# A change to a kernel

A Trainium2 kernel in raw Bass. Each change is traced through the code before it is run; then its result is given, and at the end why.

## The inputs

From the reference program:

~~~python
D_MODEL = 1024
BATCH = 1
SEQ = 1024
DEPTH = 1
DEC_BATCH = 8
DEC_SEQ = 4
PAST_LEN = 1024
PAGE_SIZE = 128
ATT_HEADS = 8
ATT_HEAD_DIM = 64
ATT_QK_W = ATT_HEADS * 2 * ATT_HEAD_DIM
ATT_V_W = ATT_HEADS * 2 * ATT_HEAD_DIM
Q_BLOCK = 128
S5_CH = 16
S5_WIDTH = D_MODEL
S5_GROUPS = S5_WIDTH // S5_CH
S5_STATE = 64
IN_COLS = 2 * ATT_QK_W + ATT_V_W + S5_WIDTH + 2 * D_MODEL
IN_SPLITS = (ATT_QK_W,
             2 * ATT_QK_W,
             2 * ATT_QK_W + ATT_V_W,
             2 * ATT_QK_W + ATT_V_W + S5_WIDTH,
             2 * ATT_QK_W + ATT_V_W + S5_WIDTH + D_MODEL)
PEER_HEADS = 8
PEER_KEY_DIM = 256
PEER_N_KEYS = 128
PEER_N_EXPERTS = PEER_N_KEYS * PEER_N_KEYS
PEER_TOPK = 16
PEER_BLOCK = 128
RMS_EPS = 1e-6
kernel_name = "hybrid_diffattn_s5_peer_step"
~~~

The reference program's inputs, by name, type and shape:

~~~text
x_prompt: float32 [1, 1024, 1024]
x_sample: float32 [8, 4, 1024]
cache_k: float32 [1, 80, 128, 8, 128]
cache_v: float32 [1, 80, 128, 8, 128]
state_s5_re: float32 [1, 8, 64, 64]
state_s5_im: float32 [1, 8, 64, 64]
page_table: int32 [8, 8]
norm_mix_g: float32 [1, 1024]
w_in: float32 [1, 1024, 6144]
lambda_q1: float32 [1, 64]
lambda_k1: float32 [1, 64]
lambda_q2: float32 [1, 64]
lambda_k2: float32 [1, 64]
subln_g: float32 [1, 128]
s5_a_re: float32 [1, 64, 64]
s5_a_im: float32 [1, 64, 64]
s5_log_step: float32 [1, 64]
s5_b_re: float32 [1, 64, 64, 16]
s5_b_im: float32 [1, 64, 64, 16]
s5_c_re: float32 [1, 64, 16, 64]
s5_c_im: float32 [1, 64, 16, 64]
s5_d: float32 [1, 64, 16]
w_glu: float32 [1, 1024, 1024]
b_glu: float32 [1, 1024]
w_proj_att: float32 [1, 1024, 1024]
w_proj_s5: float32 [1, 1024, 1024]
w_out: float32 [1, 1024, 1024]
norm_ffn_g: float32 [1, 1024]
peer_w_query: float32 [1, 1024, 2048]
peer_sub_keys: float32 [1, 8, 2, 128, 128]
peer_u: float32 [1, 16384, 1024]
peer_v: float32 [1, 16384, 1024]
norm_final_g: float32 [1024]
~~~

## The kernel

This version passes the check below. Parts that the changes do not touch are left out, as marked.

~~~python
from contextlib import ExitStack
import math
import numpy as np
import concourse.bass as bass
from concourse import mybir
F32 = mybir.dt.float32
U32 = mybir.dt.uint32
I32 = mybir.dt.int32
ALU = mybir.AluOpType
ACT = mybir.ActivationFunctionType
AX = mybir.AxisListType
P = 128
D = 1024
KC = D // P
SEQ = 1024
NSEQ, NNEW = 8, 4
NS = NSEQ * NNEW
T = SEQ + NS
TT = SEQ // P
NC3 = 3
CW = T // NC3
H = 8
# ... lines 23 to 27 left out
PAGES = 8
PH, PK, TOPK = 8, 128, 16
# ... lines 30 to 41 left out
def hybrid_step(nc, dr, out):
    root = ExitStack()
    with root:
        started = {n: root.enter_context(nc.semaphore(n)) for n in START_AT_ONE}
        def sem(name):
            return started[name] if name in started else root.enter_context(nc.semaphore(name))
        def sbuf(stack, name, shape, dt=F32):
            return stack.enter_context(nc.sbuf_tensor(name, shape, dt))
        ps = root.enter_context(nc.psum_tensor("ps", [P, 8, 512], F32))
        ident = sbuf(root, "ident", [P, P])
# ... lines 52 to 57 left out
        def lay(at, shape, dt=F32):
            n = int(np.prod(shape))
            assert at + n <= ARENA, (at, shape)
            flat = arena[:, at:at + n]
            if dt != F32:
                flat = flat.bitcast(dt)
            names = [f"d{i}" for i in range(len(shape))]
            if len(shape) == 1:
                return flat
            return flat.rearrange(f"p ({' '.join(names)}) -> p {' '.join(names)}",
                                  **{m: s for m, s in zip(names[1:], shape[1:])})
# ... lines 69 to 78 left out
        const_in, lam_in = sem("const_in"), sem("lam_in")
# ... lines 80 to 325 left out
        with nc.Block() as block:
# ... lines 327 to 332 left out
            def _(pe):
                for q in range(G // 8):
                    if q >= 2:
                        pe.wait_ge(k_free, 2 * (q - 1))
                    for j in range(8):
                        gp, par_ = 4 * q + j // 2, j % 2
                        half = slice(64 * par_, 64 * par_ + 64)
# ... lines 340 to 396 left out
        with nc.Block() as block:
            @block.tensor
            def _(pe):
# ... lines 400 to 409 left out
                for gp in range(GP):
# ... lines 411 to 415 left out
                    for par_ in range(2):
                        half = slice(64 * par_, 64 * par_ + 64)
# ... lines 418 to 469 left out
        with nc.Block() as block:
            @block.vector
            def _(dve):
# ... lines 473 to 488 left out
                for dst, src, lam_, how in ((0, 0, 0, ALU.add), (0, 1, 1, ALU.subtract), (1, 0, 1, ALU.add), (1, 1, 0, ALU.add)):
                    dve.wait_ge(rec, m)
                    nc.vector.tensor_tensor(t8, h0[:, src], wide(pw[:, NNEW, lam_, :]), ALU.mult).then_inc(rec, 1)
# ... lines 492 to 504 left out
        with nc.Block() as block:
            @block.tensor
            def _(pe):
                for q in range(G // 16):
                    if q >= 2:
                        pe.wait_ge(y_free, 2 * (q - 1))
                    for j in range(16):
                        g, par_ = 16 * q + j, j % 2
                        half = slice(64 * par_, 64 * par_ + 64)
# ... lines 514 to 520 left out
                for q in range(G // 8):
# ... lines 522 to 524 left out
                    for j in range(8):
                        g, par_ = 8 * q + j, j % 2
                        half = slice(64 * par_, 64 * par_ + 64)
# ... lines 528 to 556 left out
            def _(dve):
                n = N_CARRIED
                for b in range(GP // BG):
# ... lines 560 to 565 left out
                    for k, (r, q) in enumerate(((0, 0), (1, 0), (1, 1), (0, 1))):
# ... lines 567 to 572 left out
                    nc.vector.tensor_tensor(to[0], to[0], late[2], ALU.subtract).then_inc(rec, 1)
                    nc.vector.tensor_tensor(to[1], to[1], late[3], ALU.add).then_inc(rec, 1)
                    n += 4
        NB = TT + 1
# ... lines 577 to 588 stand in the diff
        scr_h2 = nc.dram_tensor("scr_h2", (T, D), F32, kind="Internal").ap()
        scr_s = nc.dram_tensor("scr_s", (NB, P, 2 * PH * PK), F32, kind="Internal").ap()
        scr_o = nc.dram_tensor("scr_o", (NS, D), F32, kind="Internal").ap()
        z_all = scr_z.rearrange("p (c t) -> p c t", c=KC)
        h_all = scr_h.rearrange("p (c t) -> p c t", c=KC)
        AT_Z, AT_S5O, AT_H, AT_MT, AT_WB, AT_GATE = 0, 8448, 11776, 15104, 18432, 21504
        A = 27268
        def take(shape, dt=F32):
            nonlocal A
            at, A = A, A + int(np.prod(shape))
            return lay(at, shape, dt)
        RING, AHEAD, KCH = 8, 6, 15
        HEADS = TT * PH + 2
        SLOTS = HEADS * TOPK
        PAIRS = SLOTS // 2
        HALF = TOPK // 2
# ... lines 605 to 625 left out
        def block_rows(b):
            return (P if b < TT else NS), slice(b * P, b * P + (P if b < TT else NS))
        def head_block(g):
            return min(g // PH, TT)
        def chunk_of(b):
            return [c for c, (lo, hi) in enumerate(CHUNKS) if lo <= b < hi][0]
        def first_pair(b):
            return b * PH * HALF
        def end_pair(b):
            return first_pair(b + 1) if b < TT else PAIRS
        def on_pe(p):
            return p >= PAIRS_FRONT
        v_before_pe = [sum(2 for p in range(n) if on_pe(p)) for n in range(PAIRS + 1)]
        v_before_dve = [2 * n - v_before_pe[n] for n in range(PAIRS + 1)]
        pe_blocks = [b for b in range(NB) if v_before_pe[end_pair(b)] > v_before_pe[first_pair(b)]]
        def row_freed(s):
            if on_pe(s // 2):
# ... lines 643 to 656 stand in the diff
            return h2_in[b % 2], sum(64 if k == TT else 16 for k in range(b % 2, b + 1, 2))
        def load_scores(pool, g):
            if g >= 4:
                pool.wait_ge(tk_done, g - 3)
            if g < TT * PH:
                pool.dma_start(scores_in[:, g % 4].rearrange("p k n -> p (k n)"),
                               scr_s[g // PH, :, 2 * PK * (g % PH):2 * PK * (g % PH + 1)]).then_inc(sc_in[g % 4], 16)
            else:
                for q in range(P // NS):
                    h = 2 * q + g - TT * PH
                    pool.dma_start(scores_in[q * NS:(q + 1) * NS, g % 4].rearrange("p k n -> p (k n)"),
                                   scr_s[TT, 0:NS, 2 * PK * h:2 * PK * (h + 1)]).then_inc(sc_in[g % 4], 16)
        def load_h2(pool, b):
# ... lines 670 to 673 left out
            else:
                for q in range(P // NS):
                    pool.dma_start(h2r[q * NS:(q + 1) * NS, b % 2, :], scr_h2[SEQ:T, :]).then_inc(h2_in[b % 2], 16)
# ... lines 677 to 691 left out
        def pool_step(pool, p):
            if p == -1:
                pool.dma_start(iota, dr["iota16"]).then_inc(pc_in, 16)
                pool.dma_start(g_fin, dr["g_fin_row"].broadcast_to([P, D])).then_inc(pc_in, 16)
                pool.dma_start(spread, dr["spread"]).then_inc(pc_in, 16)
# ... lines 697 to 768 left out
        def gate_norm(dve, g):
            dve.wait_ge(ex_d, g + 1)
            nc.vector.reciprocal(gsum[:, g % 4:g % 4 + 1], gsum[:, g % 4:g % 4 + 1]).then_inc(gt_v, 1)
# ... lines 772 to 831 left out
        def gate_exp(act, g):
            act.wait_ge(tk_done, g + 1)
            nc.scalar.activation(gates[:, g % 4, :], logit[:, g % 4, :], ACT.Exp,
                                 accum_out=gsum[:, g % 4:g % 4 + 1]).then_inc(ex_d, 1)
        def act_step(act, p):
# ... lines 837 to 840 left out
            if p < PAIRS:
# ... lines 842 to 851 left out
                for q in range(2):
                    last = nc.scalar.activation(wgt[:, k + q:k + q + 1], gates[:, g % 4, 2 * r + q:2 * r + q + 1], ACT.Copy,
                                                scale=act_out[:, p % 2, q:q + 1])
# ... lines 855 to 879 left out
        def pe_step(pe, p):
            if not (0 < p <= PAIRS and on_pe(p - 1)):
                return
            for s in (2 * p - 2, 2 * p - 1):
                g, n = s // TOPK, v_before_pe[s // 2] + s % 2
                b = head_block(g)
                m, at = P if b < TT else NS, pe_blocks.index(b)
# ... lines 887 to 901 left out
        def peer_dve(dve, upto):
            for p in range(done_pairs["dve"], upto):
                dve_step(dve, p)
            done_pairs["dve"] = max(upto, done_pairs["dve"])
        def peer_act(act, upto):
            for p in range(done_pairs["act"], upto):
                act_step(act, p)
            done_pairs["act"] = max(upto, done_pairs["act"])
        def peer_pe(pe, upto):
            for p in range(done_pairs["pe"], upto):
                pe_step(pe, p)
            done_pairs["pe"] = max(upto, done_pairs["pe"])
# ... lines 914 to 925 left out
        def share(c, stage, i, n):
            if c == 0:
                return -1
            s = STAGES.index(stage)
            return PAIRS_BEFORE[c] + sum(PAIR_PLAN[c][:s]) + PAIR_PLAN[c][s] * (i + 1) // n
# ... lines 931 to 934 left out
        acc_ready, fa, fv, gl_used, prod, hz_in, z_out, vs_in, v_ready, v_free = (sem(n) for n in names)
        v_out = [sem(f"v_out{k}") for k in range(2)]
        n_fa, n_fv = 0, 0
        def load_tile(sp, m):
            if m < N_TILES:
                if m >= NWB:
                    sp.wait_ge(acc_ready, m - NWB + 1)
                sp.dma_start(wbuf[m % NWB], dr["w_stat"][stream[m]]).then_inc(w_in[m % NWB], 16)
# ... lines 943 to 948 left out
        def chunk_cols(c):
            lo, hi = CHUNKS[c]
            return lo * P, min(hi * P, T)
        def load_hT(sp, c):
            lo, hi = chunk_cols(c)
            sp.dma_start(lay(AT_H, [KC, hi - lo]), h_all[:, :, lo:hi]).then_inc(hz_in, 16)
        def load_zT(sp, c):
            lo, hi = chunk_cols(c)
            sp.dma_start(lay(AT_Z, [KC, hi - lo]), z_all[:, :, lo:hi]).then_inc(hz_in, 16)
# ... lines 958 to 962 left out
        with nc.Block() as block:
            @block.sync
            def _(sp):
# ... lines 966 to 970 left out
                sp.dma_start(subln[:, :], dr["subln"]).then_inc(z_out, 16)
                sp.wait_ge(z_free, 2 * KC + 1)
                lo, hi = chunk_cols(0)
                sp.dma_start(z_all[:, :, hi:T], zT_all[:, :, hi:T]).then_inc(z_out, 16)
                sp.wait_ge(z_out, 32)
                sp.wait_ge(hz_in, 16)
# ... lines 977 to 1003 left out
        def sem_again(name):
            return spent.pop() if spent else sem(name)
        def stage_glu(c):
            lo, hi = chunk_cols(c)
# ... lines 1008 to 1010 left out
            with nc.Block(no_gpsimd_drain=True) as block:
# ... lines 1012 to 1016 left out
                def _(pe):
                    if c:
                        pe.wait_ge(hz_in, 16 + 32 * c)
# ... lines 1020 to 1025 left out
                def _(act):
                    for j in range(KC):
# ... lines 1028 to 1030 left out
                        nc.scalar.activation(gate[:, j % 2, 0:W], ps[:, j % 4, 0:W], ACT.Sigmoid,
                                             bias=b_glu[:, j:j + 1]).then_inc(fa, 1)
# ... lines 1033 to 1040 left out
                def _(pool):
                    peer_pool(pool, share(c, "glu", 0, 1))
        def stage_merge(c, stage, fold):
            lo, hi = chunk_cols(c)
            W, m0, fa0, fv0, pr0 = hi - lo, first_tile(c, stage), n_fa, n_fv, c * KC
# ... lines 1046 to 1048 left out
            with nc.Block(no_gpsimd_drain=True) as block:
                @block.sync
                def _(sp):
                    for j in range(2 * KC):
                        load_tile(sp, m0 + j + NWB)
                        if j in (4, 8):
                            k = j // 8
                            sp.dma_start(slab[:, k].rearrange("p a b -> p (a b)"), dr["w_mov"][slab_no + k]).then_inc(vs_in, 16)
# ... lines 1057 to 1063 stand in the diff
                        if j >= 4 and j % 2:
                            pe.wait_ge(fv, fv0 + j // 2 - 1)
                        stat_tile(pe, m0 + j, j % 4, other if j % 2 else hT, W)
                        if j % 2:
                            peer_pe(pe, share(c, stage, j // 2, KC))
# ... lines 1069 to 1095 left out
        def stage_values(c):
            lo, hi = chunk_cols(c)
            b0, b1 = CHUNKS[c]
            hT, v_slab, vst = lay(AT_H, [KC, hi - lo]), lay(AT_Z, [2, KC, 512]), lay(AT_S5O, [2, D])
            with nc.Block(no_gpsimd_drain=True) as block:
# ... lines 1101 to 1123 left out
                def _(act):
                    for b in range(b0, b1):
# ... lines 1126 to 1128 left out
                        for k in range(2):
                            act.wait_ge(v_ready, 2 * b + k + 1)
                            nc.scalar.activation(vst[0:rows, b % 2, 512 * k:512 * (k + 1)], ps[0:rows, (2 * b + k) % 4, :],
                                                 ACT.Copy).then_inc(v_free, 1)
# ... lines 1133 to 1145 left out
        qs, ks = lay(25600, [H, NS]), lay(25856, [H, NS])
# ... lines 1147 to 1149 left out
        (at_in, ko_ready, ko_free, s_ready, s_masked, m_ready, e_ready, l_ready, p_ready, t_ready, t_free,
         o_ready, o_free, ss_ready, rt_ready, on_ready, oT_ready, oT_free, qs_ready, part) = (sem_again(n) for n in names)
        hist_in, vh_in, ko_out, k_out = ([sem_again(f"{n}{k}") for k in range(2)] for n in ("hist_in", "vh_in", "ko_out", "k_out"))
        n_units = 0
        def stage_attention(c):
            lo, hi = chunk_cols(c)
# ... lines 1156 to 1162 left out
            with nc.Block(no_gpsimd_drain=True) as block:
                @block.sync
                def _(sp):
                    sp.dma_start(causal, dr["causal"]).then_inc(at_in, 16)
                    def head_in(h):
                        if c:
                            sp.dma_start(kslot[:, h % 2, 0:lo], scr_k[h, :, 0:lo]).then_inc(hist_in[h % 2], 16)
# ... lines 1170 to 1172 left out
                    def k_rows_out(h):
# ... lines 1174 to 1176 left out
                        if sampled:
                            sp.dma_start(out["k"][SEQ:T, h * P:(h + 1) * P], ko[0:NS, h % 2, nf, :]).then_inc(ko_out[h % 2], 16)
# ... lines 1179 to 1198 left out
                def _(pe):
# ... lines 1200 to 1214 left out
                    def scores(h, i):
                        u, at = u0 + h * nf + i, b0 + i
                        if i == 0 and c:
                            pe.wait_ge(hist_in[h % 2], 16 * (hist_before + h // 2 + 1))
                        for b in range(2):
                            half = slice(64 * b, 64 * b + 64)
# ... lines 1221 to 1227 left out
                    def head(h):
                        more = h + 1 < H
                        for i in range(nf):
                            u, at = u0 + h * nf + i, b0 + i
# ... lines 1232 to 1270 left out
                def _(act):
# ... lines 1272 to 1282 left out
                    def exps(h, i):
                        u, w = u0 + h * nf + i, (b0 + i + 1) * P
                        for b in range(2):
                            act.wait_ge(m_ready, 2 * u + b + 1)
                            nc.scalar.activation(ex[:, u % 2, b, 0:w], ps[:, 2 * b:2 * b + 2, :].rearrange("p a n -> p (a n)")[:, 0:w],
                                                 ACT.Exp, bias=nmax[:, u % 2, b:b + 1],
                                                 accum_out=lsum[:, u % 2, b:b + 1]).then_inc(e_ready, 1)
                    def head(h):
                        more = h + 1 < H
                        for i in range(nf):
                            u, w = u0 + h * nf + i, (b0 + i + 1) * P
                            act.wait_ge(t_ready, u + 1)
                            nc.scalar.activation(pT[:, 0:b0 + i + 1, :].rearrange("p j n -> p (j n)"),
                                                 ps[:, 4:6, :].rearrange("p a n -> p (a n)")[:, 0:w], ACT.Copy).then_inc(t_free, 1)
# ... lines 1297 to 1308 left out
                        nc.scalar.activation(attT[:, h, 0:nf * P], ps[:, 6, 0:nf * P], ACT.Copy, scale=subln[:, 0:1]).then_inc(oT_free, 1)
# ... lines 1310 to 1315 left out
                def _(dve):
                    def k_in(h):
# ... lines 1318 to 1320 left out
                        nc.vector.tensor_copy(kslot[:, h % 2, lo:hi], ps[:, 7, 0:W]).then_inc(fv, 1)
                    def samples_in(h):
# ... lines 1323 to 1325 left out
                        nc.vector.tensor_copy(ks[:, h, :], kslot[:, h % 2, SEQ:T]).then_inc(qs_ready, 1)
                    def maxima(h, i):
                        u, w = u0 + h * nf + i, (b0 + i + 1) * P
                        for b in range(2):
# ... lines 1330 to 1334 left out
                            nc.vector.tensor_reduce(nmax[:, u % 2, b:b + 1], flat[:, 0:w], AX.X, ALU.max,
                                                    negate=True).then_inc(m_ready, 1)
                    def probabilities(h, i):
# ... lines 1338 to 1340 left out
                        nc.vector.reciprocal(two, two).then_inc(l_ready, 1)
# ... lines 1342 to 1355 left out
                    def head(h):
# ... lines 1357 to 1376 left out
                        nc.vector.reciprocal(ssq[:, 0:nf], ssq[:, 0:nf]).then_inc(rt_ready, 1)
# ... lines 1378 to 1385 left out
                    for h in range(H):
                        head(h)
                @block.gpsimd
                def _(pool):
# ... lines 1390 to 1397 stand in the diff
        causal_new, pick = lay(24800, [NSEQ, NS]), lay(25056, [NS])
# ... lines 1399 to 1415 stand in the diff
                    sp.dma_start(pgs[0:1, :], dr["pages"]).then_inc(pg_in, 16)
                    sp.dma_start(causal_new[0:ROWS].rearrange("p a b -> p (a b)"), dr["causal_new"]).then_inc(dc_in, 16)
                    sp.dma_start(pick[0:ROWS, :], dr["pick"]).then_inc(dc_in, 16)
# ... lines 1419 to 1502 stand in the diff
                        act.wait_ge(on_free, s + 1)
# ... lines 1504 to 1526 stand in the diff
                def _(dve):
                    def probs_in(s):
                        dve.wait_ge(ptn_ready, s + 1)
                        nc.vector.tensor_copy(pTs[:, 0:PAGES, :].rearrange("p a b -> p (a b)"), ps[:, 7, 0:PAGES * NS])
                        nc.vector.tensor_copy(pTs[0:NS, PAGES, :], ps[0:NS, 7, PAGES * NS:(PAGES + 1) * NS]).then_inc(ptn_free, 1)
                    def values_out(s):
                        dve.wait_ge(on_acc, s + 1)
# ... lines 1534 to 1543 stand in the diff
                    dve.wait_ge(dc_in, 64)
                    nl = neg_lam[0:ROWS, 1:2]
                    nc.vector.tensor_scalar(t_s[0:ROWS, :], nl, -1.0, 1.0, ALU.mult, ALU.add).then_inc(sgn_v, 1)
# ... lines 1547 to 1581 stand in the diff
            with nc.Block(no_gpsimd_drain=True) as block:
# ... lines 1583 to 1589 stand in the diff
                    o, q, r = osm[0:NS], osq[0:NS], ss_s[0:NS]
                    s2 = (1.0 - LAM_INIT) ** 2
                    nc.vector.tensor_tensor(q, o, o, ALU.mult).then_inc(n_v, 1)
                    dve.wait_ge(n_v, 1)
                    nc.vector.tensor_reduce(r, q, AX.X, ALU.add).then_inc(n_v, 1)
# ... lines 1595 to 1597 left out
                    nc.vector.reciprocal(r, r).then_inc(n_v, 1)
                    dve.wait_ge(n_v, 4)
                    nc.vector.tensor_tensor(o, o, r.unsqueeze(2).broadcast_to([NS, H, P]), ALU.mult).then_inc(n_v, 1)
                @block.tensor
                def _(pe):
                    pe.wait_ge(n_v, 5)
                    for h in range(H):
# ... lines 1605 to 1607 left out
                def _(act):
# ... lines 1609 to 1611 left out
                    nc.scalar.activation(attT[:, :, hi - lo - NS:hi - lo], ps[:, 0, 0:H * NS].rearrange("p (h t) -> p h t", h=H),
                                         ACT.Copy, scale=subln[:, 0:1]).then_inc(n_a, 1)
        xr, hn = lay(8448, [2, D]), [lay(10496, [D]), lay(11776, [D])]
        hg, g_row, ss6 = lay(12800, [2, D]), lay(21504, [D]), lay(23040, [2])
        AT_H2T = 23072
        names = ("gr_in", "x1_acc", "x1_ready", "g_sq", "g_ms", "g_rt", "g_rc", "g_xn", "g_xT", "g_hT", "hg_ready")
        gr_in, x1_acc, x1_ready, g_sq, g_ms, g_rt, g_rc, g_xn, g_xT, g_hT, hg_ready = (sem_again(n) for n in names)
        xg_in, x1_out, hg_out = ([sem_again(f"{n}{k}") for k in range(2)] for n in ("xg_in", "x1_out", "hg_out"))
        def stage_out(c):
            lo, hi = chunk_cols(c)
            b0, b1 = CHUNKS[c]
            W = hi - lo
            mT, o_slab, h2T = lay(AT_MT, [KC, W]), lay(AT_Z, [2, KC, 512]), lay(AT_H2T, [KC, W])
            with nc.Block(no_gpsimd_drain=True) as block:
# ... lines 1626 to 1631 stand in the diff
                        sp.dma_start(scr_x1[tok, :], xr[0:rows, b % 2, :]).then_inc(x1_out[b % 2], 16)
                        sp.wait_ge(hg_ready, b + 1)
                        sp.dma_start(scr_h2[tok, :], hg[0:rows, b % 2, :]).then_inc(hg_out[b % 2], 16)
                    for b in range(b0, b1):
                        rows, tok = block_rows(b)
                        if b >= b0 + 2:
                            sp.wait_ge(x1_out[b % 2], 16 * (b // 2))
                            sp.wait_ge(g_xn, b - 1)
                        sp.dma_start(xr[0:rows, b % 2, :], dr["x"][tok, :]).then_inc(xg_in[b % 2], 16)
# ... lines 1641 to 1646 stand in the diff
                @block.tensor
                def _(pe):
                    def turn(b):
                        rows, tok = block_rows(b)
# ... lines 1651 to 1653 left out
                        for i in range(KC):
                            last = nc.tensor.transpose(ps[:, 4 + i // 4, (i % 4) * P:(i % 4) * P + rows],
                                                       hn[b % 2][0:rows, i * P:(i + 1) * P], ident[0:rows, 0:rows])
# ... lines 1657 to 1672 left out
                def _(dve):
                    dve.wait_ge(gr_in, 16 * (c + 1))
                    for b in range(b0, b1):
# ... lines 1676 to 1683 left out
                        nc.vector.tensor_scalar(s, s, 1.0 / D, EPS, ALU.mult, ALU.add).then_inc(g_ms, 1)
                        dve.wait_ge(g_rt, b + 1)
                        nc.vector.reciprocal(s, s).then_inc(g_rc, 1)
# ... lines 1687 to 1699 left out
                def _(act):
                    for b in range(b0, b1):
# ... lines 1702 to 1708 left out
                        nc.scalar.activation(hn[k][0:rows, :], x1, ACT.Square, accum_out=s).then_inc(g_sq, 1)
                        act.wait_ge(g_ms, b + 1)
                        nc.scalar.activation(s, s, ACT.Sqrt).then_inc(g_rt, 1)
                        act.wait_ge(g_rc, b + 1)
                        nc.scalar.activation(hn[k][0:rows, :], x1, ACT.Copy, scale=s).then_inc(g_xn, 1)
                        peer_act(act, share(c, "out", b - b0, b1 - b0))
# ... lines 1715 to 1721 stand in the diff
            lo, hi = chunk_cols(c)
            b0, b1 = CHUNKS[c]
            W, m0, fa0, h0_ = hi - lo, first_tile(c, "query"), n_fa, c * PH
            nf = min(b1, TT) - b0
            sampled = b1 == NB
            h2T = lay(AT_H2T, [KC, W])
            out_before = 16 * c * (PH // 2)
            stores = 2 if sampled else 1
# ... lines 1730 to 1736 stand in the diff
                        sp.dma_start(scr_s[b0:b0 + nf, :, cols].rearrange("b p n -> p b n"), stage_s[:, h % 2, 0:nf, :]
                                     ).then_inc(s_out[h % 2], 16)
                        if sampled:
                            sp.dma_start(scr_s[TT, 0:NS, cols], stage_s[0:NS, h % 2, nf, :]).then_inc(s_out[h % 2], 16)
                    for h in range(PH):
                        for k in range(2):
                            load_tile(sp, m0 + 2 * h + k + NWB)
                        if h == 2 and c + 1 < len(CHUNKS):
                            load_zT(sp, c + 1)
                            load_hT(sp, c + 1)
                        if h:
                            scores_out(h - 1)
                    scores_out(PH - 1)
                    for k in range(2):
                        sp.wait_ge(s_out[k], out_before + 16 * stores * (PH // 2))
                @block.tensor
# ... lines 1753 to 1767 stand in the diff
                        stat_tile(pe, m0 + j, j % 4, h2T, W)
                        if j:
                            head_scores((j - 1) // 2, (j - 1) % 2)
                        peer_pe(pe, share(c, "query", j, 2 * PH))
                    head_scores(PH - 1, 1)
                @block.scalar
                def _(act):
                    for j in range(2 * PH):
# ... lines 1776 to 1778 left out
                        nc.scalar.activation(qT[:, j % 2, 0:W], ps[:, j % 4, 0:W], ACT.Copy).then_inc(fa, 1)
                        peer_act(act, share(c, "query", j, 2 * PH))
                @block.vector
                def _(dve):
                    def copy_out(h):
                        at = 4 + 2 * (h % 2)
# ... lines 1785 to 1888 left out
def kernel(**inputs):
# ... lines 1890 to 1893 left out
    dr = {n: nc.dram_tensor("in_" + n, a.shape, mybir.dt.from_np(a.dtype), kind="ExternalInput").ap()
# ... lines 1895 to 1901 left out
    sp = r["out_s5_prompt"].reshape(128, 2, 32)
# ... lines 1903 to 1911 left out
~~~

## The check

Each version is built for the chip and then run in the instruction-level simulator with its race detector on. The run must end, and the outputs must be finite and agree with the reference within bounds. A version can fail by a data race, a semaphore race, a deadlock, NaN or inf, wrong values, a read of memory that it has not written, or a refusal by the build. The simulator fills memory that was never written with NaN and refuses most reads of bytes that still belong to an earlier tile. The race detector takes semaphore waits and drains, with what follows from them, as order. Queue order serves between TensorE's matmuls and transposes, except in the row-tile case below; on another engine it does not order a compute instruction's write after an earlier compute instruction's read, whatever the distance. It also counts as data races, when nothing orders them, two engines on one PSUM bank and 32-partition quadrant, reads included; two matmuls from different row tiles of one tiling mode into one bank and quadrant; and two Pool instructions in which different Q7 cores both read or both write the same 16 partitions, the cores being counted from each operand's start partition. A wait on an engine's compute instruction covers its earlier compute instructions. Most reads of SBUF or PSUM bytes last written under another tensor's name are refused, padding included.

## Change 1, to the kernel above

~~~diff
--- before.py
+++ after.py
@@ -577,12 +577,13 @@
         CHUNKS = ((0, 2), (2, 5), (5, NB))
         STAGES = ("glu", "s5", "v", "att", "dec", "ga", "out", "query")
         PAIR_PLAN = ((0, 0, 0, 0, 0, 0, 0, 0),
-                     (6, 12, 7, 24, 0, 12, 5, 16),
-                     (7, 14, 9, 27, 50, 14, 6, 17))
+                     (7, 14, 9, 27, 0, 14, 7, 18),
+                     (8, 15, 10, 28, 40, 15, 8, 18))
         PAIRS_BEFORE = [0, 0]
         for plan in PAIR_PLAN[1:]:
             PAIRS_BEFORE.append(PAIRS_BEFORE[-1] + sum(plan))
-        PAIRS_FRONT = PAIRS_BEFORE.pop()
+        PAIRS_FRONT = PAIRS_BEFORE[-1]
+        ROWS_AT = [PAIRS_BEFORE[c] + sum(PAIR_PLAN[c][:-1]) for c in range(len(CHUNKS))]
         scr_z = nc.dram_tensor("scr_z", (P, KC * T), F32, kind="Internal").ap()
         scr_k = nc.dram_tensor("scr_k", (H, P, T), F32, kind="Internal").ap()
         scr_x1 = nc.dram_tensor("scr_x1", (T, D), F32, kind="Internal").ap()
@@ -643,14 +644,13 @@
                 return v_pe, v_before_pe[s // 2] + s % 2 + 1
             return v_dve, v_before_dve[s // 2] + s % 2 + 1
         def step_scores(g):
-            return -1 if g < 3 else max(HALF * (g - 3), PAIRS_BEFORE[chunk_of(head_block(g))])
+            return -1 if g < 3 else max(HALF * (g - 3), PAIRS_BEFORE[chunk_of(head_block(g)) + 1])
         def step_h2(b):
-            return -1 if b < 2 else max(first_pair(b - 1) + 2, PAIRS_BEFORE[chunk_of(b)])
+            return -1 if b < 2 else max(first_pair(b - 1) + 2, ROWS_AT[chunk_of(b)])
         def step_x1(b):
-            return -1 if b < 2 else max(first_pair(b - 1) + 12, PAIRS_BEFORE[chunk_of(b)])
-        for c, (lo, hi) in enumerate(CHUNKS[1:], 1):
-            assert PAIRS_BEFORE[c + 1 if c + 1 < len(CHUNKS) else c] >= 0
-            assert PAIRS_BEFORE[c] <= HALF * (PH * lo - 2), (c, PAIRS_BEFORE)
+            return -1 if b < 2 else max(first_pair(b - 1) + 12, ROWS_AT[chunk_of(b)])
+        for g in range(2, HEADS):
+            assert step_scores(g) <= HALF * (g - 2), (g, step_scores(g))
         def score_sem(g):
             return sc_in[g % 4], sum(64 if k >= TT * PH else 16 for k in range(g % 4, g + 1, 4))
         def h2_sem(b):
@@ -1057,7 +1057,7 @@
                 @block.tensor
                 def _(pe):
                     if fold:
-                        pe.wait_ge(hz_in, 16 + 32 * c + 16 * (c == len(CHUNKS) - 1))
+                        pe.wait_ge(hz_in, 16 + 32 * c)
                     for j in range(2 * KC):
                         if j >= 4 and j % 2 == 0:
                             pe.wait_ge(fa, fa0 + j // 2 - 1)
@@ -1390,8 +1390,9 @@
                     peer_pool(pool, share(c, "att", 0, 1))
         NK = SEQ + NS
         ROWS = 2 * H * NNEW
-        kpg, kT = lay(0, [2, D]), lay(2 * D, [2, H, P])
-        vpg = [lay(at, [D]) for at in (11776, 12800, 13824, 4096, 5120, 6144, 7168, 21504)]
+        NKB, NVB = 3, 4
+        kpg, kT = lay(0, [NKB, D]), lay(3 * D, [2, H, P])
+        vpg = [lay(at, [D]) for at in (5120, 6144, 7168, 21504)]
         es, qpad, pTs, o4 = lay(22528, [NK]), lay(23584, [H * (ROWS + 8)]), lay(24160, [PAGES + 1, NS]), lay(24448, [2 * P])
         sgn, c_new, nm_s, l_s, t_s, first_s = (lay(24704 + j, [1]) for j in range(6))
         pgs, ss_s = lay(24712, [NSEQ * PAGES], I32), lay(24776, [H])
@@ -1399,17 +1400,22 @@
         v_new = lay(26112, [D])
         osm, osq = lay(0, [H, P]), lay(D, [H, P])
         n_phys = dr["cache_k"].shape[0]
-        names = ("dc_in", "pg_in", "vp_in", "q_zero", "qp_ready", "kt_ready", "kt_free", "page_used", "sn_ready",
+        N_PAGES = NSEQ * PAGES
+        N_STEPS = N_PAGES + 12
+        def value_step(m):
+            return (m // PAGES + 1) * PAGES + (4, 5, 6, 7, 9, 9, 10, 10)[m % PAGES]
+        names = ("dc_in", "pg_in", "q_zero", "qp_ready", "kt_ready", "kt_free", "page_used", "sn_ready", "v_used",
                  "sn_masked", "mn_ready", "en_ready", "ln_ready", "pn_ready", "ptn_ready", "ptn_free", "on_acc", "on_free",
                  "o_out", "sgn_v", "os_in", "n_v", "n_a", "n_pe")
-        (dc_in, pg_in, vp_in, q_zero, qp_ready, kt_ready, kt_free, page_used, sn_ready, sn_masked, mn_ready, en_ready,
+        (dc_in, pg_in, q_zero, qp_ready, kt_ready, kt_free, page_used, sn_ready, v_used, sn_masked, mn_ready, en_ready,
          ln_ready, pn_ready, ptn_ready, ptn_free, on_acc, on_free, o_out, sgn_v, os_in, n_v, n_a, n_pe) = (sem_again(n) for n in names)
-        kp_in = [sem_again(f"kp_in{k}") for k in range(2)]
+        kp_in = [sem_again(f"kp_in{k}") for k in range(NKB)]
+        vp_in = [sem_again(f"vp_in{k}") for k in range(NVB)]
         flat_s = ps[0:ROWS, 4:7, :].rearrange("p a n -> p (a n)")
         def stage_sample(c):
             lo, hi = chunk_cols(c)
             attT = lay(AT_S5O, [KC, hi - lo])
-            n_all = NSEQ * PAGES
+            n_all = N_STEPS
             with nc.Block(no_gpsimd_drain=True) as block:
                 @block.sync
                 def _(sp):
@@ -1419,84 +1425,85 @@
                     sp.dma_start(first_s[0:ROWS, :], dr["first"]).then_inc(dc_in, 16)
                     sp.dma_start(v_new[0:NS, :], out["v"][SEQ:T, :]).then_inc(dc_in, 16)
                     sp.wait_ge(pg_in, 16)
-                    for s in range(NSEQ):
-                        for p in range(PAGES):
-                            n = s * PAGES + p
-                            if n >= 2:
-                                sp.wait_ge(kt_ready, n - 1)
+                    for t in range(-NKB, N_STEPS):
+                        n = t + NKB
+                        if n < N_PAGES:
+                            if n >= NKB:
+                                sp.wait_ge(kt_ready, n - NKB + 1)
                             page = sp.value_load(pgs[0:1, n:n + 1], min_val=0, max_val=n_phys - 1)
-                            sp.dma_start(kpg[:, p % 2, :], dr["cache_k"][bass.ds(page, 1)].rearrange("a p n -> (a p) n")
-                                         ).then_inc(kp_in[p % 2], 16)
-                            if p == 5:
-                                if s:
-                                    sp.wait_ge(on_acc, s)
-                                for v in range(PAGES):
-                                    page = sp.value_load(pgs[0:1, s * PAGES + v:s * PAGES + v + 1], min_val=0, max_val=n_phys - 1)
-                                    sp.dma_start(vpg[v], dr["cache_v"][bass.ds(page, 1)].rearrange("a p n -> (a p) n")
-                                                 ).then_inc(vp_in, 16)
+                            sp.dma_start(kpg[:, n % NKB, :], dr["cache_k"][bass.ds(page, 1)].rearrange("a p n -> (a p) n")
+                                         ).then_inc(kp_in[n % NKB], 16)
+                        for m in range(N_PAGES):
+                            if t != (value_step(m - NVB) if m >= NVB else value_step(0) - NVB + m):
+                                continue
+                            if m >= NVB:
+                                sp.wait_ge(v_used, m - NVB + 1)
+                            page = sp.value_load(pgs[0:1, m:m + 1], min_val=0, max_val=n_phys - 1)
+                            sp.dma_start(vpg[m % NVB], dr["cache_v"][bass.ds(page, 1)].rearrange("a p n -> (a p) n")
+                                         ).then_inc(vp_in[m % NVB], 16)
                 def out_rows(h):
-                    return slice(32 * (h % 4), 32 * (h % 4) + NNEW), slice((1 + h // 4) * P, (2 + h // 4) * P)
+                    return ps[32 * (h % 4):32 * (h % 4) + NNEW, 6 + h // 4, 384:512]
                 @block.tensor
                 def _(pe):
-                    def page_scores(s, p):
-                        pe.wait_ge(kt_free, s * PAGES + p + 1)
+                    def page_scores(n):
+                        p = n % PAGES
+                        pe.wait_ge(kt_free, n + 1)
                         for h in range(H):
                             last = nc.tensor.matmul(flat_s[:, p * P:(p + 1) * P], qpad[:, h * ROWS:(h + 1) * ROWS],
-                                                    kT[:, p % 2, h, :], start=(h == 0), stop=(h == H - 1))
+                                                    kT[:, n % 2, h, :], start=(h == 0), stop=(h == H - 1), skip_group_check=True)
                         last.then_inc(page_used, 1)
                     def probabilities_back(s):
                         pe.wait_ge(pn_ready, s + 1)
                         if s:
-                            pe.wait_ge(ptn_free, s)
+                            pe.wait_ge(on_free, s)
                         for p in range(PAGES + 1):
                             w = P if p < PAGES else NS
                             last = nc.tensor.matmul(ps[0:w, 7, p * NS:(p + 1) * NS], es[0:ROWS, p * P:p * P + w], pick[0:ROWS, :],
-                                                    start=True, stop=True)
+                                                    start=True, stop=True, skip_group_check=True)
                         last.then_inc(ptn_ready, 1)
-                    def outputs(s):
-                        pe.wait_ge(ptn_free, s + 1)
-                        pe.wait_ge(vp_in, 16 * PAGES * (s + 1))
-                        for half in range(H // 4):
-                            for p in range(PAGES + 1):
-                                for h in range(4 * half, 4 * half + 4):
-                                    rows, cols = out_rows(h)
-                                    k = P if p < PAGES else NS
-                                    values = vpg[p][:, h * P:(h + 1) * P] if p < PAGES else v_new[0:NS, h * P:(h + 1) * P]
-                                    last = nc.tensor.matmul(ps[rows, 6, cols], pTs[0:k, p, NNEW * h:NNEW * (h + 1)], values,
-                                                            start=(p == 0), stop=(p == PAGES), skip_group_check=True)
-                        last.then_inc(on_acc, 1)
-                    def sequence(s):
-                        pe.wait_ge(qp_ready, s + 1)
-                        for p in range(PAGES):
-                            n = s * PAGES + p
-                            pe.wait_ge(kp_in[p % 2], s * 64 + 16 * (p // 2 + 1))
+                    def page_outputs(m):
+                        s, p = m // PAGES, m % PAGES
+                        if p == 0:
+                            pe.wait_ge(ptn_free, s + 1)
+                        pe.wait_ge(vp_in[m % NVB], 16 * (m // NVB + 1))
+                        for h in range(H):
+                            last = nc.tensor.matmul(out_rows(h), pTs[0:P, p, NNEW * h:NNEW * (h + 1)], vpg[m % NVB][:, h * P:(h + 1) * P],
+                                                    start=(p == 0), stop=False, skip_group_check=True)
+                        last.then_inc(v_used, 1)
+                        if p == PAGES - 1:
+                            for h in range(H):
+                                last = nc.tensor.matmul(out_rows(h), pTs[0:NS, PAGES, NNEW * h:NNEW * (h + 1)],
+                                                        v_new[0:NS, h * P:(h + 1) * P], start=False, stop=True, skip_group_check=True)
+                            last.then_inc(on_acc, 1)
+                    pe.wait_ge(dc_in, 64)
+                    for n in range(N_STEPS):
+                        s, p = n // PAGES, n % PAGES
+                        if n < N_PAGES:
+                            if p == 0:
+                                pe.wait_ge(qp_ready, s + 1)
+                            pe.wait_ge(kp_in[n % NKB], 16 * (n // NKB + 1))
                             if n >= 2:
                                 pe.wait_ge(kt_free, n - 1)
                             for h in range(H):
-                                last = nc.tensor.transpose(ps[:, 2 * (p % 2) + h // 4, (h % 4) * P:(h % 4 + 1) * P],
-                                                           kpg[:, p % 2, h * P:(h + 1) * P], ident[:, :])
+                                last = nc.tensor.transpose(ps[:, 2 * (n % 2) + h // 4, (h % 4) * P:(h % 4 + 1) * P],
+                                                           kpg[:, n % NKB, h * P:(h + 1) * P], ident[:, :])
                             last.then_inc(kt_ready, 1)
                             if p == 1 and s:
                                 pe.wait_ge(en_ready, s)
                             if p:
-                                page_scores(s, p - 1)
-                            if p == 2 and s:
-                                probabilities_back(s - 1)
-                            if p == 4 and s:
-                                outputs(s - 1)
-                            peer_pe(pe, share(c, "dec", n, n_all))
-                        page_scores(s, PAGES - 1)
-                        if s:
-                            pe.wait_ge(on_free, s)
-                        for h in range(H):
-                            last = nc.tensor.matmul(flat_s[:, SEQ:NK], qpad[:, h * ROWS:(h + 1) * ROWS], ks[:, h, :],
-                                                    start=(h == 0), stop=(h == H - 1))
-                        last.then_inc(sn_ready, 1)
-                    pe.wait_ge(dc_in, 64)
-                    for s in range(NSEQ):
-                        sequence(s)
-                    probabilities_back(NSEQ - 1)
-                    outputs(NSEQ - 1)
+                                page_scores(n - 1)
+                        for m in range(N_PAGES):
+                            if value_step(m) == n:
+                                page_outputs(m)
+                        if p == 3 and 0 < s <= NSEQ:
+                            probabilities_back(s - 1)
+                        if n < N_PAGES and p == PAGES - 1:
+                            page_scores(n)
+                            for h in range(H):
+                                last = nc.tensor.matmul(flat_s[:, SEQ:NK], qpad[:, h * ROWS:(h + 1) * ROWS], ks[:, h, :],
+                                                        start=(h == 0), stop=(h == H - 1), skip_group_check=True)
+                            last.then_inc(sn_ready, 1)
+                        peer_pe(pe, share(c, "dec", n, n_all))
                 @block.scalar
                 def _(act):
                     def o_store(s):
@@ -1504,23 +1511,24 @@
                         for g in range(4):
                             act.dma_start(scr_o[s * NNEW:(s + 1) * NNEW, :].rearrange("r (b g n) -> r g b n", b=2, g=4)[:, g],
                                           o4[32 * g:32 * g + NNEW, :].rearrange("r (b n) -> r b n", b=2)).then_inc(o_out, 16)
-                    for s in range(NSEQ):
-                        for p in range(PAGES):
-                            n = s * PAGES + p
+                    for n in range(N_STEPS):
+                        s, p = n // PAGES, n % PAGES
+                        if n < N_PAGES:
                             act.wait_ge(kt_ready, n + 1)
                             if n >= 2:
                                 act.wait_ge(page_used, n - 1)
-                            nc.scalar.activation(kT[:, p % 2].rearrange("p h n -> p (h n)"),
-                                                 ps[:, 2 * (p % 2):2 * (p % 2) + 2, :].rearrange("p a n -> p (a n)"),
+                            nc.scalar.activation(kT[:, n % 2].rearrange("p h n -> p (h n)"),
+                                                 ps[:, 2 * (n % 2):2 * (n % 2) + 2, :].rearrange("p a n -> p (a n)"),
                                                  ACT.Copy).then_inc(kt_free, 1)
-                            peer_act(act, share(c, "dec", n, n_all))
-                        act.wait_ge(mn_ready, s + 1)
-                        if s:
-                            act.wait_ge(ptn_ready, s)
-                        nc.scalar.activation(es[0:ROWS, :], flat_s[:, 0:NK], ACT.Exp, bias=nm_s[0:ROWS, :],
-                                             accum_out=l_s[0:ROWS, :]).then_inc(en_ready, 1)
-                        if s:
-                            o_store(s - 1)
+                        if p == 4 and s >= 2:
+                            o_store(s - 2)
+                        peer_act(act, share(c, "dec", n, n_all))
+                        if n < N_PAGES and p == PAGES - 1:
+                            act.wait_ge(mn_ready, s + 1)
+                            if s:
+                                act.wait_ge(ptn_ready, s)
+                            nc.scalar.activation(es[0:ROWS, :], flat_s[:, 0:NK], ACT.Exp, bias=nm_s[0:ROWS, :],
+                                                 accum_out=l_s[0:ROWS, :]).then_inc(en_ready, 1)
                     o_store(NSEQ - 1)
                     act.wait_ge(o_out, 64 * NSEQ)
                 @block.vector
@@ -1534,10 +1542,9 @@
                         if s:
                             dve.wait_ge(o_out, 64 * s)
                         for g in range(4):
-                            last = nc.vector.tensor_copy(o4[32 * g:32 * g + NNEW, :], ps[32 * g:32 * g + NNEW, 6, P:3 * P])
+                            rows = slice(32 * g, 32 * g + NNEW)
+                            last = nc.vector.tensor_copy(o4[rows, :].rearrange("p (a n) -> p a n", a=2), ps[rows, 6:8, 384:512])
                         last.then_inc(on_free, 1)
-                    def scale(s):
-                        nc.vector.tensor_scalar(es[0:ROWS, :], es[0:ROWS, :], c_new[0:ROWS, 0:1], None, ALU.mult).then_inc(pn_ready, 1)
                     diag_q = qpad.rearrange("p (h x) -> p h x", x=ROWS + 2 * NNEW)
                     nc.vector.memset(qpad, 0.0).then_inc(q_zero, 1)
                     dve.wait_ge(q_zero, 1)
@@ -1547,35 +1554,33 @@
                     dve.wait_ge(sgn_v, 1)
                     nc.vector.tensor_scalar(sgn[0:ROWS, :], first_s[0:ROWS, :], t_s[0:ROWS, 0:1], nl, ALU.mult, ALU.add).then_inc(sgn_v, 1)
                     dve.wait_ge(sgn_v, 2)
-                    for s in range(NSEQ):
-                        if s:
-                            dve.wait_ge(sn_ready, s)
-                        for b in range(2):
-                            half = slice(64 * b, 64 * b + 64)
-                            last = nc.vector.tensor_copy(diag_q[half, :, NNEW * b:NNEW * (b + 1)], qs[half, :, s * NNEW:(s + 1) * NNEW])
-                        last.then_inc(qp_ready, 1)
-                        if s:
-                            scale(s - 1)
-                        peer_dve(dve, share(c, "dec", s * PAGES + 1, n_all))
-                        if s:
+                    for n in range(N_STEPS):
+                        s, p = n // PAGES, n % PAGES
+                        if p == 0 and s < NSEQ:
+                            if s:
+                                dve.wait_ge(sn_ready, s)
+                            for b in range(2):
+                                half = slice(64 * b, 64 * b + 64)
+                                last = nc.vector.tensor_copy(diag_q[half, :, NNEW * b:NNEW * (b + 1)], qs[half, :, s * NNEW:(s + 1) * NNEW])
+                            last.then_inc(qp_ready, 1)
+                        if p == 0 and 0 < s <= NSEQ:
+                            dve.wait_ge(en_ready, s)
+                            nc.vector.reciprocal(l_s[0:ROWS, :], l_s[0:ROWS, :]).then_inc(ln_ready, 1)
+                            dve.wait_ge(ln_ready, 2 * s - 1)
+                            nc.vector.tensor_tensor(c_new[0:ROWS, :], l_s[0:ROWS, :], sgn[0:ROWS, :], ALU.mult).then_inc(ln_ready, 1)
+                            dve.wait_ge(ln_ready, 2 * s)
+                            nc.vector.tensor_scalar(es[0:ROWS, :], es[0:ROWS, :], c_new[0:ROWS, 0:1], None, ALU.mult).then_inc(pn_ready, 1)
+                        if p == 3 and 2 <= s:
+                            values_out(s - 2)
+                        if p == 3 and 0 < s <= NSEQ:
                             probs_in(s - 1)
-                        peer_dve(dve, share(c, "dec", s * PAGES + 3, n_all))
-                        if s:
-                            values_out(s - 1)
-                        peer_dve(dve, share(c, "dec", s * PAGES + 7, n_all))
-                        dve.wait_ge(sn_ready, s + 1)
-                        new = flat_s[:, SEQ:NK]
-                        nc.vector.tensor_tensor(new, new, causal_new[0:ROWS, s, :], ALU.add).then_inc(sn_masked, 1)
-                        dve.wait_ge(sn_masked, s + 1)
-                        nc.vector.tensor_reduce(nm_s[0:ROWS, :], flat_s[:, 0:NK], AX.X, ALU.max, negate=True).then_inc(mn_ready, 1)
-                        dve.wait_ge(en_ready, s + 1)
-                        nc.vector.reciprocal(l_s[0:ROWS, :], l_s[0:ROWS, :]).then_inc(ln_ready, 1)
-                        dve.wait_ge(ln_ready, s * 2 + 1)
-                        nc.vector.tensor_tensor(c_new[0:ROWS, :], l_s[0:ROWS, :], sgn[0:ROWS, :], ALU.mult).then_inc(ln_ready, 1)
-                        dve.wait_ge(ln_ready, s * 2 + 2)
-                    scale(NSEQ - 1)
-                    probs_in(NSEQ - 1)
-                    values_out(NSEQ - 1)
+                        peer_dve(dve, share(c, "dec", n, n_all))
+                        if n < N_PAGES and p == PAGES - 1:
+                            dve.wait_ge(sn_ready, s + 1)
+                            new = flat_s[:, SEQ:NK]
+                            nc.vector.tensor_tensor(new, new, causal_new[0:ROWS, s, :], ALU.add).then_inc(sn_masked, 1)
+                            dve.wait_ge(sn_masked, s + 1)
+                            nc.vector.tensor_reduce(nm_s[0:ROWS, :], flat_s[:, 0:NK], AX.X, ALU.max, negate=True).then_inc(mn_ready, 1)
                 @block.gpsimd
                 def _(pool):
                     peer_pool(pool, share(c, "dec", 0, 1))
@@ -1583,7 +1588,6 @@
                 @block.sync
                 def _(sp):
                     sp.dma_start(osm[0:NS].rearrange("p h n -> p (h n)"), scr_o).then_inc(os_in, 16)
-                    load_hT(sp, c)
                 @block.vector
                 def _(dve):
                     dve.wait_ge(os_in, 16)
@@ -1626,6 +1630,7 @@
                 @block.sync
                 def _(sp):
                     sp.dma_start(g_row, dr["g_ffn_row"].broadcast_to([P, D])).then_inc(gr_in, 16)
+                    sp.dma_start(keys_first.rearrange("p m k -> p (m k)"), dr["keys"][:, 0:4 * PK]).then_inc(keys_in, 16)
                     def rows_out(b):
                         rows, tok = block_rows(b)
                         sp.wait_ge(x1_ready, b + 1)
@@ -1641,6 +1646,7 @@
                         if b > b0:
                             rows_out(b - 1)
                     rows_out(b1 - 1)
+                    sp.wait_ge(keys_in, 32 * c + 16)
                     for b in range(b1 - 2, b1):
                         sp.wait_ge(x1_out[b % 2], 16 * (b // 2 + 1))
                         sp.wait_ge(hg_out[b % 2], 16 * (b // 2 + 1))
@@ -1715,7 +1721,8 @@
                 @block.gpsimd
                 def _(pool):
                     peer_pool(pool, share(c, "out", 0, 1))
-        keys, qT, stage_s = lay(8448, [2 * PH, PK]), lay(10496, [2, 416]), lay(4096, [2, 4, 2 * PK])
+        keys_first, keys_rest = lay(22528, [4, PK]), lay(8448, [2 * PH - 4, PK])
+        qT, stage_s = lay(10496, [2, 416]), lay(4096, [2, 4, 2 * PK])
         keys_in, s_acc, s_copied = sem_again("keys_in"), sem_again("s_acc"), sem_again("s_copied")
         s_out = [sem_again(f"s_out{k}") for k in range(2)]
         def stage_queries(c):
@@ -1730,7 +1737,7 @@
             with nc.Block(no_gpsimd_drain=True) as block:
                 @block.sync
                 def _(sp):
-                    sp.dma_start(keys.rearrange("p m k -> p (m k)"), dr["keys"]).then_inc(keys_in, 16)
+                    sp.dma_start(keys_rest.rearrange("p m k -> p (m k)"), dr["keys"][:, 4 * PK:]).then_inc(keys_in, 16)
                     def scores_out(h):
                         sp.wait_ge(s_copied, h0_ + h + 1)
                         cols = slice(2 * PK * h, 2 * PK * (h + 1))
@@ -1753,15 +1760,17 @@
                 def _(pe):
                     def head_scores(h, k):
                         j, at = 2 * h + k, 4 + 2 * (h % 2)
+                        key = keys_first[:, j, :] if j < 4 else keys_rest[:, j - 4, :]
+                        if j == 4:
+                            pe.wait_ge(keys_in, 32 * (c + 1))
                         pe.wait_ge(fa, fa0 + j + 1)
                         if h >= 2 and k == 0:
                             pe.wait_ge(s_copied, h0_ + h - 1)
                         for t in range(b1 - b0):
                             rows = P if t < nf else NS
                             last = nc.tensor.matmul(ps[0:rows, at + t // 2, (t % 2) * 2 * PK + k * PK:(t % 2) * 2 * PK + (k + 1) * PK],
-                                                    qT[:, j % 2, t * P:t * P + rows], keys[:, j, :], start=True, stop=True)
+                                                    qT[:, j % 2, t * P:t * P + rows], key, start=True, stop=True)
                         last.then_inc(s_acc, 1)
-                    pe.wait_ge(keys_in, 16 * (c + 1))
                     for j in range(2 * PH):
                         if j >= 4:
                             pe.wait_ge(fa, fa0 + j - 3)
~~~

### Trace

1. Hunks in order.
- `PAIR_PLAN` gets new counts; `PAIRS_BEFORE` keeps its last entry; `ROWS_AT` is new.
- `step_scores`, `step_h2`, `step_x1` move; a new assert runs over g.
- The `hz_in` wait in `stage_merge` loses a term.
- `kpg` has 3 slots, `kT` moves to 3072, `vpg` has 4 slots.
- `value_step`, `N_STEPS`, `v_used`, per-slot `vp_in`.
- The SP loop is flattened; `out_rows` now gives `ps[rows, 6 + h // 4, 384:512]`; the PE loop is rewritten.
- The ACT loop is rewritten.
- `values_out` reads banks 6:8; the DVE loop is rewritten.
- `load_hT` after the sample stage is removed.
- `keys` splits into `keys_first` (loaded in `stage_out`) and `keys_rest`, both on `keys_in`.

2. Plan numbers. Sums are 96 and 142, so `PAIRS_BEFORE` = [0, 0, 96, 238] and `ROWS_AT` = [0, 78, 220]. Assert: g=16 (chunk 1) gives max(104, 96) ≤ 112; g=40 (chunk 2) gives max(296, 238) ≤ 304; g=3 gives 0 ≤ 8. It holds. Chunk 1 scores are stored in its query stage, which ends at pair 96; g=16 loads at 104. Chunk 2 scores load from 296, past 238. `step_h2(2)` = max(66, 78) = 78, the first pair of chunk 1's query stage, after `stage_out` waited on `hg_out`; its first use is pair 128. `step_h2(5)` = 258. The step bodies are left out.

3. Layout. `kpg` 0..3072, `kT` 3072..5120, `vpg` 5120..8192 and 21504..22528, `es` from 22528. None reach `AT_S5O` 8448, `AT_H` 11776 or `AT_WB` 18432. `hT` survives the sample stage, so the reload and its 16 on `hz_in` leave together; for c=2 the wait is 80, matching the wait in `stage_glu`. All views are of `arena`, so no name changes.

4. Keys. `keys_first` spans 22528..23040, between `g_row` (ends 22528) and `ss6` (23040). `keys_in` reaches 32c+16, which SP waits for in `stage_out`; the next DMA is in the next block, and PE waits for 32(c+1) before j=4. Each wait has one possible set of increments. Whether the name `keys_in` is bound before `stage_out` is called: it is assigned in the enclosing scope before any call that follows the definitions, and the calls are left out.

5. Schedule. `value_step` for sequence s: pages 0..3 at steps 8(s+1)+4..7, pages 4,5 at 8(s+2)+1, pages 6,7 at 8(s+2)+2. The last is m=63 at 64+10 = 74 < 76. SP loads m=0..3 at t=8..11, m=4 at t=12 after `v_used` ≥ 1, m=8 at t=`value_step(4)`=17. K load n=t+3 waits `kt_ready` ≥ t+1, produced in PE step t. V load at t waits `v_used` from PE step t. PE needs m=4 at step 17, loaded at t=12. Slots are released before refill; no cycle.

6. Cross-engine cycle? PE step 19: `probabilities_back(1)` waits `pn_ready` 2 (DVE step 16) and `on_free` 1 (DVE step 19, `values_out(0)`, which waits `on_acc` 1 from PE step 18). DVE then runs `probs_in(1)`. ACT step 20 `o_store(0)` waits `on_free` 1. Steps reach 75, s=9, p=3: `values_out(7)` runs, `o_store(6)` at step 68, `o_store(7)` after the loop. `o_out` totals 512. No deadlock is visible.

7. Accumulation bits. `flat_s` is banks 4..6; pages fill banks 4 and 5, the new scores sit in bank 6 columns 0..32 on ROWS = 64 partitions, quadrants 0 and 1. Output groups: h=0..3 in bank 6, h=4..7 in bank 7, one quadrant each, columns 384:512. For sequence 0 the groups open at step 12 with `start=(p == 0)` and close at step 18. In between, step 15 (n=15, p=7) issues `matmul(flat_s[:, SEQ:NK], ..., start=(h == 0))` for sequence 1 into bank 6. The Trainium skill, PSUM — Partial Sum Buffer, states that a first matmul clears the written-bits of the whole bank on the quadrants it writes, and that a later matmul without the flag overwrites where the bit is clear. So page 4 at step 17 overwrites the sums of pages 0..3 for heads 0 and 1. This yields wrong finite values for sequences 0..6, with `skip_group_check=True` set on these matmuls. Bank 7 is safe: `probabilities_back` runs at steps 11 and 19, outside 12..18.

8. Bank 6 against other engines. After `sn_ready` s+1 at step 8s+7, DVE adds the mask to bank 6 and reduces it, then ACT reads `flat_s[:, 0:NK]` with Exp. PE writes bank 6 in `page_outputs`. At step 15, page 3 precedes the `sn_ready` matmul in queue order, so DVE comes after it. At step 16 no page is scheduled. At step 17, `pe.wait_ge(en_ready, s)` with s=2 precedes pages 4 and 5, covering the Exp of sequence 1 and, through `mn_ready`, the DVE accesses. At step 65 (n ≥ 64), the `en_ready` wait lies inside `if n < N_PAGES`, so it is not issued. Step 65 runs m with 8(s+1)+9 = 65, s=6: m=52, 53. These write bank 6 quadrants 0 and 1, while DVE masks and reduces sequence 7 after `sn_ready` 8 (step 63) and ACT then exponentiates it.

9. Does another wait close step 65? PE's waits there are `vp_in[0]` ≥ 224 and `vp_in[1]` ≥ 224, for loads issued at t=60 and 61 after `v_used`, all before the masking. Step 64 has only `peer_pe`, and the dec pairs lie at 157..197, under `PAIRS_FRONT` 238, so `on_pe` is false and `pe_step` returns. The wait on `pn_ready` 8 comes at step 67, after the writes. Nothing orders PE's writes at steps 65 and 66 against DVE's add and reduce or ACT's Exp on bank 6. The same skill page says different columns in one bank and quadrant still collide, and the check counts this as a data race.

10. Remaining bank pairs. `values_out(s-2)` at DVE step 8s+3 reads banks 6:8 after `on_acc`; PE's next write to bank 7 waits `on_free`, and next writes to bank 6 follow in queue order. ACT's Exp of sequence s-1 precedes it via DVE's `en_ready` wait. `probs_in` reads bank 7, and page 0 waits `ptn_free`. `pTs` is rewritten after `ptn_ready`, which follows the previous pages in PE order. The dropped `ptn_free` wait in `probabilities_back` is covered by `on_free` s, later on DVE. `kT` reuse: ACT waits `page_used` n-1; counts stay one per page. `es` reuse waits `ptn_ready` s. The `qpad` rewrite waits `sn_ready`. These close.

11. Weighing. Two faults are certain from the printed lines. The bit clearing of step 7 happens earlier in time but shows only when outputs are compared after the run ends. The unordered bank 6 access of steps 8 and 9 lacks any ordering on every schedule and is met during the run by the race detector. The forecast is a data race, with wrong values as the next candidate.

Verdict before the run: it fails with a data race (chance of passing: 3 in 100).

### Result

The version failed with a data race.

~~~text
PsumBankConflict: PSUM bank conflict (core 0): DVE READ(ps) and the earlier PE WRITE(ps) both use PSUM bank 6, partitions 0-31, and nothing orders them: the earlier instruction is PE instruction #5720 and engine DVE is only synchronized with PE instructions through #5719.
Prior Instruction I-20261 :  PE Matmult wait:S[vp_in0]>=224 out=[dt.float32@ps_set+3456:[[4096, 4], [1, 128]]] in=[dt.float32@arena_set+5120:[[52900, 128], [1, 128]], dt.float32@arena_set+24288:[[52900, 128], [1, 4]]] start_tensor_calc=False stop_tensor_calc=False tile_size=(128, 32) tile_position=(0, 0) 
Current Instruction I-21704 : DVE TensorTensor wait:S[lam_in]>=8 out=[dt.float32@ps_set+3072:[[4096, 64], [1, 32]]] in=[dt.float32@ps_set+3072:[[4096, 64], [1, 32]], dt.float32@arena_set+25024:[[52900, 64], [1, 32]]] op=AluOpType.add  update:S[sn_masked]++1
~~~

## Trying a fix

Steps 8 and 9 found it: PE #5720 waits `vp_in0` at 224, so it is m=52 at step 65, and DVE's `sn_masked` add meets it in bank 6. Step 7 found the second fault, the cleared bits. Both end if `out_rows` leaves bank 6; bank 7's lower columns are free by then.

~~~diff
--- before.py
+++ after.py
@@ -1443,5 +1443,5 @@
                                          ).then_inc(vp_in[m % NVB], 16)
                 def out_rows(h):
-                    return ps[32 * (h % 4):32 * (h % 4) + NNEW, 6 + h // 4, 384:512]
+                    return ps[32 * (h % 4):32 * (h % 4) + NNEW, 7, 256 + P * (h // 4):256 + P * (h // 4 + 1)]
                 @block.tensor
                 def _(pe):
@@ -1469,5 +1469,5 @@
                         for h in range(H):
                             last = nc.tensor.matmul(out_rows(h), pTs[0:P, p, NNEW * h:NNEW * (h + 1)], vpg[m % NVB][:, h * P:(h + 1) * P],
-                                                    start=(p == 0), stop=False, skip_group_check=True)
+                                                    start=(p == 0 and h < 4), stop=False, skip_group_check=True)
                         last.then_inc(v_used, 1)
                         if p == PAGES - 1:
@@ -1544,5 +1544,5 @@
                         for g in range(4):
                             rows = slice(32 * g, 32 * g + NNEW)
-                            last = nc.vector.tensor_copy(o4[rows, :].rearrange("p (a n) -> p a n", a=2), ps[rows, 6:8, 384:512])
+                            last = nc.vector.tensor_copy(o4[rows, :], ps[rows, 7, 256:512])
                         last.then_inc(on_free, 1)
                     diag_q = qpad.rearrange("p (h x) -> p h x", x=ROWS + 2 * NNEW)
~~~

Bank 6 then holds only new scores, so neither the add nor a score start meets an output group. Outputs overlap probability columns 256:288, but page 0 waits `ptn_free` and the next probabilities wait `on_free`. Heads 0 to 3 clear each quadrant's bits; heads 4 to 7 then overwrite on page 0 without a start. The risks are that rule in the simulator and left-out lines of the new pair plan, keys or row steps, reached only after this point. Chance of passing: 83 in 100.

The patched version passed the check.

The patched version passed, so the run confirms the race gone and the outputs within bounds; it was not run on a chip. It tested the three edits only together. The patch cures both faults, adds no wait and keeps the staggered value pages. Of the change, only the placement of the outputs in banks 6 and 7 is given up. Issuing `pe.wait_ge(en_ready, s)` at step 65 too, where s is 8, would close the race alone, not the cleared bits. It would have to stop at `NSEQ`, because at step 73 s is 9 and ACT raises `en_ready` only 8 times, so PE would hang there.

## Why change 1 failed

Two engines on one bank and quadrant collide even at disjoint columns; the rule is in the message and in the Trainium skill, PSUM — Partial Sum Buffer. A chip would be harmed if they overlap: status 1004, wrong reads, dropped writes (not run). Before the change, the last `outputs` followed the `pn_ready` wait in `probabilities_back`, and each call finished all its pages before the next `start=(h == 0)` into bank 6.

The trace in hindsight. Steps 8 and 9 decided it, and what they say of step 65 is borne out by the message. Step 2 rested on left-out step bodies, step 3 on `hT` surviving left-out code, and step 4 on left-out calls for `keys_in`; the patched version leaves those lines unchanged and passes, which settles them for the simulator. The wrong values of step 7 were not seen in a run: the race stopped the check first, and the patched version no longer has output groups in bank 6.

To carry over. When nested loops are flattened into a step loop with drain steps past the last input, check each wait under the `n < N_PAGES` kind of guard against the work that still runs in those steps. When an accumulation group is stretched over steps, list every other engine access and every first matmul in its PSUM bank and quadrant during that span.
